# A change to a kernel

A Trainium2 kernel in raw Bass. Each change is traced through the code before it is run; then its result is given, and at the end why.

## The inputs

From the reference program:

~~~python
D_MODEL = 1024
BATCH = 1
SEQ = 256
DEPTH = 2
DEC_BATCH = 8
DEC_SEQ = 1
PAST_LEN = 1024
PAGE_SIZE = 128
HEAD_DIM = 64
DSWA_GROUPS = ((128, 1), (512, 4), (2048, 16))
HEADS_PER_GROUP = 2
A_HEADS = HEADS_PER_GROUP * len(DSWA_GROUPS)
A_WIDTH = A_HEADS * HEAD_DIM
A_OUT = HEADS_PER_GROUP * HEAD_DIM
CONV_WIDTH = 384
CONV_K = 3
C_HEADS = 4
C_DK = 64
C_DV = 64
C_WIDTH = C_HEADS * C_DK
CHUNK = 64
N_BRANCH = 3
D_FF = 4 * D_MODEL
ROPE_THETA = 10000.0
EPS = 1e-6
NEG_BIG = -1e30
LB_FLOOR = 1e-30
IN_COLS = 3 * A_WIDTH + 3 * CONV_WIDTH + 4 * C_WIDTH + N_BRANCH * D_MODEL
kernel_name = 'hybrid_dilated_conv_hgrn2_step'
_drawn_inputs = setup_inputs
def setup_inputs(seed: int = 0) -> dict:
    key = jax.random.key(seed)
    ks = jax.random.split(key, 24)
    d = D_MODEL
    def nrm(k, shape, scale=1.0):
        return jax.random.normal(k, shape, jnp.float32) * scale
    def kv_shape(win):
        return (DEPTH, DEC_BATCH, win, 2, HEADS_PER_GROUP, HEAD_DIM)
    return {
        'x_prompt': nrm(ks[0], (BATCH, SEQ, d)),
        'x_sample': nrm(ks[1], (DEC_BATCH, DEC_SEQ, d)),
        'cache_kv_w128': nrm(ks[2], kv_shape(DSWA_GROUPS[0][0])),
        'cache_kv_w512': nrm(ks[3], kv_shape(DSWA_GROUPS[1][0])),
        'cache_kv_w2048': nrm(ks[4], kv_shape(DSWA_GROUPS[2][0])),
        'state_conv': nrm(ks[5], (DEPTH, DEC_BATCH, CONV_K - 1, CONV_WIDTH)),
        'state_hgrn': nrm(ks[6], (DEPTH, DEC_BATCH, C_HEADS, C_DK, C_DV), 0.3),
        'w_in': nrm(ks[7], (DEPTH, d, IN_COLS), d ** -0.5),
        'b_gate': nrm(ks[8], (DEPTH, N_BRANCH * d), 0.1),
        'norm1': 1.0 + nrm(ks[9], (DEPTH, d), 0.05),
        'conv_w': nrm(ks[10], (DEPTH, CONV_K, CONV_WIDTH), CONV_K ** -0.5),
        'hgrn_lb': nrm(ks[11], (DEPTH, C_WIDTH), 0.5),
        'hgrn_norm': 1.0 + nrm(ks[12], (DEPTH, C_WIDTH), 0.05),
        'w_pa': nrm(ks[13], (DEPTH, A_OUT, d), A_OUT ** -0.5),
        'w_pb': nrm(ks[14], (DEPTH, CONV_WIDTH, d), CONV_WIDTH ** -0.5),
        'w_pc': nrm(ks[15], (DEPTH, C_WIDTH, d), C_WIDTH ** -0.5),
        'w_o': nrm(ks[16], (DEPTH, d, d), d ** -0.5),
        'norm2': 1.0 + nrm(ks[17], (DEPTH, d), 0.05),
        'w_up': nrm(ks[18], (DEPTH, d, D_FF), d ** -0.5),
        'w_down': nrm(ks[19], (DEPTH, D_FF, d), D_FF ** -0.5),
        'norm_f': 1.0 + nrm(ks[20], (d,), 0.05),
    }
def setup_inputs(seed=0):
    import zlib
    import numpy as np
    out = dict(_drawn_inputs(seed))
    spreads = {}
    factors = {'hgrn_norm': 2.861}
    for name, (base, spread) in spreads.items():
        noise = np.random.default_rng([zlib.crc32(name.encode()), seed]).standard_normal(out[name].shape)
        drawn = base * np.exp(spread * noise) if base else spread * noise
        out[name] = __import__('jax').numpy.asarray(drawn.astype(out[name].dtype))
    for name, factor in factors.items():
        out[name] = (out[name] * factor).astype(out[name].dtype)
    return out
~~~

## The kernel

This version passes the check below. Parts that the changes do not touch are left out, as marked.

~~~python
from contextlib import ExitStack
import numpy as np
import concourse.bass as bass
from concourse import mybir
F32 = mybir.dt.float32
F32R = mybir.dt.float32r
U32 = mybir.dt.uint32
ALU = mybir.AluOpType
ACT = mybir.ActivationFunctionType
AX_X = mybir.AxisListType.X
P = 128
D_MODEL, DEPTH, PROMPT, SAMPLES, PAST = 1024, 2, 256, 8, 1024
TOK = PROMPT + SAMPLES
KT = D_MODEL // P
HD = 64
HALF = P // 2
GROUPS = ((128, 1), (512, 4), (2048, 16))
NG = len(GROUPS)
# ... lines 19 to 26 left out
CT_Q, CT_K, CT_V, CT_HB, CT_GB, CT_GC, CT_CQ, CT_CF, CT_CI, CT_CO, CT_GATE = 0, 3, 6, 9, 12, 15, 18, 20, 22, 24, 26
N_GATE = 24
PAIR_ORDER = [10, 9, 11, 12, 0, 1, 2, 3, 4, 5, 6, 7, 8] + list(range(13, 25))
# ... lines 30 to 33 left out
U_IN, U_O, U_UP, U_DN, UNITS = 0, 58, 66, 98, 130
# ... lines 35 to 38 left out
UNIT_OF = {kind: u for u, kind in enumerate(UNIT_KINDS)}
O_IN, O_O, O_UP, O_DN, OUTS = 0, 50, 58, 90, 98
RING = 4
PAIRS = UNITS // 2
LEVELS = [1, 2, 4, 8, 16, 32, 64, 128]
TURNS = (
    ["norm1"]
# ... lines 46 to 54 stand in the diff
    + [f"branch {m} {j}" for m in range(KT) for j in range(3)]
    + ["norm2"]
)
TURN = {name: i for i, name in enumerate(TURNS)}
BANK_TURNS = [len(TURNS[b::4]) for b in range(4)]
OTHER_SIGNAL = {f"branch {m} 2" for m in range(KT)}
READY_TURNS = [sum(name not in OTHER_SIGNAL for name in TURNS[b::4]) for b in range(4)]
READY_INDEX = {name: sum(t not in OTHER_SIGNAL for t in TURNS[i % 4:i + 1:4]) for name, i in TURN.items()}
# ... lines 63 to 65 left out
K_ONE, K_ID, K_BLK, K_COS, K_SIN, K_DIAG, K_HSEL = 0, 128, 256, 384, 648, 912, 936
# ... lines 67 to 71 left out
def trunk(nc, io):
    with ExitStack() as ctx:
        def sb(name, shape, dt=F32, stack=ctx):
            return stack.enter_context(nc.sbuf_tensor(name, shape, dt))
        def sem(name):
            return ctx.enter_context(nc.semaphore(name))
# ... lines 78 to 92 left out
        tok_std = sb("tok_std", [P, 2, 3])
        rstd = sb("rstd", [P, TOK])
# ... lines 95 to 151 left out
        a_full = sb("a_full", [P, RING, TOK])
# ... lines 153 to 157 left out
        ident = consts[:, K_ID:K_ID + P]
        ones = consts[:, K_ONE:K_ONE + P]
# ... lines 160 to 164 left out
        main = [ctx.enter_context(nc.psum_tensor(f"main{i}", [P, 512], F32)) for i in range(4)]
# ... lines 166 to 170 left out
        piece_landed = [sem(f"piece_landed{i}") for i in range(6)]
# ... lines 172 to 239 left out
        mix_ready, mix_hi_ready, mix_lo_ready = sem("mix_ready"), sem("mix_hi_ready"), sem("mix_lo_ready")
        u_used = sem("u_used")
        a_hi_ready, a_ready = sem("a_hi_ready"), sem("a_ready")
# ... lines 243 to 249 stand in the diff
        def use_bank(pe, l, name):
            i = TURN[name]
# ... lines 252 to 255 left out
        def take(eng, l, name):
            b = TURN[name] % 4
            eng.wait_ge(bank_ready[b], l * READY_TURNS[b] + READY_INDEX[name])
            return small[b]
        def taken(ins, name):
            ins.then_inc(bank_taken[TURN[name] % 4], 1)
        def after_taken(eng, l, name):
            i = TURN[name]
            eng.wait_ge(bank_taken[i % 4], l * BANK_TURNS[i % 4] + i // 4 + 2)
        def wait_ends(eng):
            eng.sem_inc(waits_over, 1)
        def unit_done(eng, l, u):
            eng.wait_ge(w_used, l * UNITS + 4 + u + 1)
        def z_ready(eng, l, ct):
            eng.wait_ge(out_taken, l * OUTS + 4 + OUT_OF_CT[ct] + 1)
        def x_ready(eng, l, n, m=KT - 1):
            eng.wait_ge(out_taken, l * OUTS + 4 + (0, O_O + m + 1, O_DN + m + 1)[n])
        def stepper(eng, semaphore, l, total):
            count = [0]
            def step(ins):
                count[0] += 1
                ins.then_inc(semaphore, 1)
                eng.wait_ge(semaphore, l * total + count[0])
# ... lines 279 to 283 left out
        PIECES = [(0, slice(2 * i, 2 * i + 2)) for i in range(4)] + [(1, slice(4 * i, 4 * i + 4)) for i in range(2)]
        PIECE_DONE = {3: 2, 5: 4}
        def piece_source(i):
            p, ks = PIECES[i]
            first = PAIR_ORDER[p] * 2 * P
            return io["w_in"][bass.ds(0, 1), :, first:first + 2 * P].rearrange("a (k p) n -> p (a k) n", p=P)[:, ks, :]
        def piece_raw(i):
            p, ks = PIECES[i]
            return raw[:, raw_slot(p), ks, :]
        def piece_of(w, i):
            p, ks = PIECES[i]
            return w[:, 2 * p:2 * p + 2, ks, :].rearrange("p u k n -> p k u n")
        def square_of(k):
            return gates[:, 10 + k, :]
        def raw_landings(l, p):
            slots = [raw_slot(q) for q in range(PAIRS)]
# ... lines 300 to 305 stand in the diff
        block = ctx.enter_context(nc.Block())
        @block.sync
        def _(sp):
            for i in range(4):
                ks = slice(i * KT // 4, (i + 1) * KT // 4)
                sp.dma_start(x[:, ks, :], io["xT"].rearrange("(k p) t -> p k t", p=P)[:, ks, :]).then_inc(x_in[i], 16)
            def weights(p, src, first, k=KT):
                if first is not None:
                    sp.wait_ge(w_lo_ready, first)
# ... lines 315 to 318 left out
            def piece(i):
                sp.dma_start(piece_raw(i), piece_source(i)).then_inc(piece_landed[i], 16)
            def pair(l, p):
                first = l * UNITS + 2 * p
# ... lines 323 to 329 left out
            def store(dst, src, signal=stored):
                sp.dma_start(dst, src).then_inc(signal, 16)
# ... lines 332 to 339 left out
            sp.sem_inc(stored, 16)
            sp.sem_inc(states_stored, 16)
            sp.sem_inc(s_att_ready, 1)
            for l in range(DEPTH):
# ... lines 344 to 346 left out
                for p in range(ALONE // 2):
                    if l or p:
                        pair(l, p + 1)
                    if not l and p == 1:
                        sp.dma_start(hlb[:, :, :], io["hlb"]).then_inc(hlb_in, 16)
                        sp.dma_start(par[:, :, 0:C_LB], io["params"]).then_inc(params_in, 16)
# ... lines 353 to 361 left out
                    if p == 7:
                        for g, (win, dil) in enumerate(GROUPS):
                            n = min(BAND, PAST // dil)
                            rows = io[f"cache{g}"][bass.ds(l, 1)].rearrange("l b (n d) c -> n (l b) d c", d=dil)
                            sp.dma_start(k_cache[0:n, :, g, :], rows[BAND - n:BAND, :, 0, 0:P]).then_inc(keys_in, 16)
# ... lines 367 to 399 left out
                    if 14 <= p < 14 + NG:
# ... lines 401 to 403 left out
                        rows = io[f"cache{g}"][bass.ds(l, 1)].rearrange("l b (n d) c -> n (l b) d c", d=dil)
# ... lines 405 to 422 left out
                    if 17 <= p < 21:
                        for g, (win, dil) in enumerate(GROUPS):
                            n = (win - PROMPT) * ROW // (P * ZW)
                            part = range(n)[(p - 17) * 4:(p - 17) * 4 + 4] if win > PROMPT else ()
                            if part:
                                sp.dma_start(
# ... lines 429 to 431 left out
                                    zeros[:, :].unsqueeze(1).to_broadcast([P, len(part), ZW])).then_inc(shifted, 16)
# ... lines 433 to 465 left out
                with sp.Fori(0, 4) as i:
                    for kc in range(4):
                        p = U_DN // 2 + kc
                        weights(p, io["w_down"][bass.ds(l, 1), kc * D_MODEL:(kc + 1) * D_MODEL,
                                                   bass.ds(i * 2 * P, 2 * P)].rearrange(
# ... lines 471 to 480 stand in the diff
        @block.tensor
        def _(pe):
# ... lines 483 to 486 left out
            def first_units():
                for i, (p, ks) in enumerate(PIECES):
                    us, ks = (2 * p, 2 * p + 1), range(ks.start, ks.stop)
# ... lines 490 to 498 left out
                    for u in us:
                        for k in ks:
                            mm = pe.matmul(main[u][:, 0:TOK], w_lo[:, u, k, :], h_hi[:, k, :], start=False,
                                           stop=k == KT - 1)
                        if k == KT - 1:
                            mm.then_inc(w_used, 1)
# ... lines 505 to 528 left out
            def transposes(l, name, parts):
                bank = use_bank(pe, l, name)
                for col, src in parts:
                    k, n = src.shape[0], src.size() // src.shape[0]
                    mm = pe.transpose(bank[0:n, col:col + k], src, ident[0:k, 0:k])
                done(mm, name)
            def level(l, i):
# ... lines 536 to 540 left out
                def operands(hp, h):
                    rows = slice(h * HD, (h + 1) * HD)
# ... lines 543 to 552 left out
                for hp in range(2):
                    for tb in range(2 if i < 8 else 1):
                        for h in range(2):
# ... lines 556 to 561 left out
                            mm = pe.matmul(out, kk, qq, start=True, stop=True)
                            if hp == 1 and (i == 8 or tb == 1):
                                done(mm, f"level {i} {h}")
            def scores(l, j, gs):
                banks = [use_bank(pe, l, f"scores {h} {j}") for h in range(2)]
                qs, n = (slice(0, P), P) if j == 0 else (slice(P, 2 * P), PROMPT)
                for i, g in enumerate(gs):
                    for h in range(2):
                        rows = slice(h * HD, (h + 1) * HD)
                        mm = pe.matmul(banks[h][:, i * n:(i + 1) * n], z[rows, CT_Q + g, qs], z[rows, CT_K + g, 0:n],
                                       start=True, stop=True)
                        if g == gs[-1]:
                            done(mm, f"scores {h} {j}")
            def attend(l):
                pe.wait_ge(probs_t_ready, l * 5 + 5)
                bank = use_bank(pe, l, "attend")
                for g in range(NG):
                    for h in range(2):
                        rows = slice(h * HD, (h + 1) * HD)
                        pe.matmul(bank[rows, 0:P], kv_tm[:, 0, g, 1, rows], probs_t[:, h * 9 + g, :],
                                  start=g == 0, stop=g == NG - 1)
                for g in range(NG):
                    for tb in range(2):
                        for h in range(2):
                            rows = slice(h * HD, (h + 1) * HD)
                            mm = pe.matmul(bank[rows, P:2 * P], kv_tm[:, tb, g, 1, rows],
# ... lines 588 to 600 left out
            def between(l, u):
# ... lines 602 to 609 left out
                if u == 17:
# ... lines 611 to 614 left out
                    for hp in range(2):
                        for h in range(2):
                            rows = slice(h * HD, (h + 1) * HD)
                            c = hp * PROMPT
                            pe.matmul(bank[rows, c:c + P], v_tm[:, 0, hp, rows], att[:, h, hp * 2, :],
                                      start=True, stop=True)
                            pe.matmul(bank[rows, c + P:c + 2 * P], v_tm[:, 0, hp, rows], att_far[:, h, hp, :],
                                      start=True, stop=False)
                            mm = pe.matmul(bank[rows, c + P:c + 2 * P], v_tm[:, 1, hp, rows], att[:, h, hp * 2 + 1, :],
                                           start=False, stop=True)
                    done(mm, "recurrence")
# ... lines 626 to 632 stand in the diff
                        for h in range(2):
                            rows = slice(h * HD, (h + 1) * HD)
                            for tb in range(2):
                                mm = pe.matmul(bank[rows, hp * HD:(hp + 1) * HD], k_tm[:, tb, hp, rows],
                                               v_tm[:, tb, hp, rows], start=tb == 0, stop=tb == 1)
                    done(mm, "state")
# ... lines 639 to 651 stand in the diff
                    bank = use_bank(pe, l, "sample recurrence")
                    wait_ends(pe)
                    for hp in range(2):
                        for b in range(SAMPLES):
                            for h in range(2):
                                rows = slice(h * HD, (h + 1) * HD)
                                mm = pe.matmul(bank[rows, hp * SAMPLES + b:hp * SAMPLES + b + 1],
# ... lines 659 to 665 stand in the diff
                if u == 28:
                    pe.wait_ge(o_sq_ready, l + 1)
                    for hp in range(2):
# ... lines 669 to 681 stand in the diff
                    bank = use_bank(pe, l, name)
                    for g in range(NG):
                        pe.transpose(bank[0:16, g * P:g * P + P], sc[:, g, :, :].rearrange("p b h -> p (b h)"), ident)
                    for g in range(NG):
                        c = NG * P + g * SAMPLES
# ... lines 687 to 696 stand in the diff
                    for g in range(NG):
                        wait_ends(pe)
                        pe.transpose(bank[:, g * 16:g * 16 + 16], s_rows[:, g * P:g * P + P], ident[0:16, 0:16])
                    done(pe.matmul(bank[:, 64:64 + NG * SAMPLES], hsel, new_sc[:, :, :].rearrange("p g b -> p (g b)"),
                                   start=True, stop=True), name)
                if u == 37:
                    pe.wait_ge(s_probs_t, l + 1)
                    pe.wait_ge(values_in, l * NG * 16 + NG * 16)
                    name = "sample attend"
                    bank = use_bank(pe, l, name)
                    for c in range(2):
                        for g, (win, dil) in enumerate(GROUPS):
                            n = min(BAND, PAST // dil)
                            for j in range(4):
                                b = c * 4 + j
                                mm = pe.matmul(bank[j * 32:j * 32 + 2, c * P:c * P + P], pr_s[0:n, g, b, :],
# ... lines 713 to 722 left out
            for l in range(DEPTH):
                for u, (kind, n) in enumerate(UNIT_KINDS):
# ... lines 725 to 742 left out
                    for j, (k0, nk) in enumerate(BRANCHES):
# ... lines 744 to 746 left out
                        mm = unit(slot(l, u), bank, y_hi, y_lo, k0, nk, wk0=k0)
                        if j < 2:
                            done(mm, f"branch {n} {j}")
                    mm.then_inc(w_used, 1)
                early = KT - 3
                for ms, k0, nk in (((0, 1), 0, early), ((0, 1), early, KT - early), (range(2, KT), 0, KT)):
                    for m in ms:
# ... lines 754 to 758 left out
                        mm = unit(slot(l, u), main[bank_of(l, O_O + m)], mix_hi, mix_lo, k0, nk, wk0=k0, start=k0 == 0,
                                  stop=k0 + nk == KT, per_k=per_k)
                        if k0 + nk == KT:
                            mm.then_inc(w_used, 1)
# ... lines 763 to 790 left out
            token_blocks = (0, P, TOK - P)
            pe.wait_ge(sq_ready, DEPTH * 2 + 1)
            bank = use_bank(pe, DEPTH, TURNS[0])
# ... lines 794 to 807 stand in the diff
            def split_hi(l, u, k=KT, need=None, landed=None):
                act.wait_ge(raw_landed[raw_slot(u // 2)], (raw_landings(l, u // 2) if landed is None else landed) * 16)
                act.wait_ge(w_used, l * UNITS + u + 1 if need is None else need)
                act.activation(w_hi[:, slot(l, u), 0:k, :], raw_of(u, k), ACT.Copy).then_inc(w_hi_ready, 1)
            def piece_split_hi(i):
                act.wait_ge(piece_landed[i], 16)
                act.activation(piece_of(w_hi, i), piece_raw(i).rearrange("p k (u n) -> p k u n", u=2), ACT.Copy)\
# ... lines 815 to 818 left out
            def norm_hi(l, n, k):
# ... lines 820 to 824 left out
                act.activation(h_hi[:, k, :], x[:, k, :], ACT.Copy, scale=cur[:, g + k:g + k + 1]).then_inc(h_hi_ready, 1)
# ... lines 826 to 832 left out
            def copy_bank(l, name, dst, src_of, signal):
                bank = take(act, l, name)
                act.activation(dst, src_of(bank), ACT.Copy).then_inc(signal, 1)
            def between(l, u, step, freed):
# ... lines 837 to 851 left out
                for at, i0, i1, c0, c1 in ((12, 0, 2, 0, 4), (13, 2, 4, 0, 4), (14, 0, 4, 4, 6)):
                    if u == at:
                        z_ready(act, l, CT_Q + c1 - 1)
                        for i in range(i0, i1):
                            own, other = (slice(n * HD // 2, (n + 1) * HD // 2) for n in (i, i ^ 1))
                            act.activation(swapped_qk[own, c0:c1, :], z[other, CT_Q + c0:CT_Q + c1, :], ACT.Copy)\
# ... lines 858 to 862 left out
                        freed(f"level 8 {h}", far_ready, 2 * l + h + 1)
                if u == 18:
# ... lines 865 to 871 stand in the diff
                    freed("state", state_p_ready, l + 1)
                if u == 20:
                    act.wait_ge(stored, l * STORES * 16 + 16)
# ... lines 875 to 887 stand in the diff
                        freed(f"kv T {g}", kv_tm_ready, NG * l + g + 1)
                if u == 26:
# ... lines 890 to 896 left out
                if u == 28:
                    act.wait_ge(probs_ready, l + 1)
                    for h in range(2):
                        act.activation(probs[:, h, 0:NG * P], probs[:, h, 0:NG * P], ACT.Copy, scale=stat[:, h, 0:1])
                        ins = act.activation(probs[:, h, NG * P:9 * P], probs[:, h, NG * P:9 * P], ACT.Copy,
                                             scale=stat[:, h, 1:2])
                    ins.then_inc(weighed, 1)
                if u == 29:
                    for hp in range(2):
                        copy = f"head norm {hp}"
                        bank = take(act, l, copy)
# ... lines 908 to 914 stand in the diff
                            copy_bank(l, f"probs T {i}", probs_t[:, 4 * i:4 * i + nb, :].rearrange("p b c -> p (b c)"),
                                      lambda b: b[:, 0:nb * P], probs_t_ready)
                            freed(f"probs T {i}", probs_t_ready, l * 5 + i + 1)
# ... lines 918 to 921 left out
                if u == 37:
                    act.wait_ge(yb_ready, l + 1)
                    act.activation(y_hi[:, 1:4, :], z[:, CT_GB:CT_GB + 3, :], ACT.Copy).then_inc(y_hi_ready, 1)
                    act.wait_ge(yc_ready, 2 * l + 2)
                    act.activation(y_hi[:, 4:6, :], o_c[:, :, :], ACT.Copy).then_inc(y_hi_ready, 1)
                if u == 38:
                    copy_bank(l, "sample attend", s_att[:, :], lambda b: b[:, 0:2 * P], s_att_ready)
                    freed("sample attend", s_att_ready, l + 2)
                if u == 41:
                    act.wait_ge(ya_ready, l * 2 + 2)
# ... lines 932 to 940 stand in the diff
            act.wait_ge(gain_in, 16)
            for l in range(DEPTH):
# ... lines 943 to 946 left out
                if l == 0:
# ... lines 948 to 955 left out
                    act.dma_start(consts[:, K_ID:NCONST], io["consts"][:, K_ID:NCONST]).then_inc(consts_in, 16)
                    act.dma_start(levels[:, :], io["levels"]).then_inc(levels_in, 16)
# ... lines 958 to 962 left out
                    act.dma_start(bands[:, :], io["bands"]).then_inc(bands_in, 16)
# ... lines 964 to 970 left out
                for u, (kind, n) in enumerate(UNIT_KINDS):
                    if u == 8:
                        act.wait_ge(layer_params, l + 1)
                    if kind == "in":
                        between(l, n, step, freed)
                        first, gates_done = gates_done, max(gates_done, min(3 * (n - 34), n - 26))
# ... lines 977 to 988 left out
                    if kind == "br":
                        act.wait_ge(mix_ready, l * KT + n + 1)
                        act.activation(mix_hi[:, n, :], mix[:, n % 2, :], ACT.Copy).then_inc(mix_hi_ready, 1)
# ... lines 992 to 995 left out
                with act.Fori(0, FT // 4) as i:
                    for j in range(4):
                        act.wait_ge(out_taken, l * OUTS + i * 4 + 4 + O_UP + j + 1)
                        act.wait_ge(a_ready, l * FT + i * 4 + j + 1)
                        act.activation(a_full[:, j, :], u_relu[:, j, :], ACT.Square).then_inc(u_used, 1)
                        act.wait_ge(u_used, l * FT + i * 4 + j + 5)
                        act.activation(a_hi[:, bass.ds(i * 4 + j, 1), :].rearrange("p a t -> p (a t)"),
                                       a_full[:, j, :], ACT.Copy).then_inc(a_hi_ready, 1)
# ... lines 1004 to 1015 left out
            for k in range(KT):
                x_ready(act, DEPTH - 1, 2, k)
                act.activation((u_relu, a_full)[k // RING][:, k % RING, :], x[:, k, :], ACT.Copy, scale=cur[:, C_G1 + k:C_G1 + k + 1])\
                   .then_inc(x_scaled, 1)
# ... lines 1020 to 1025 stand in the diff
                dve.wait_ge(w_hi_ready, l * UNITS + u + 1 if ready is None else ready)
                dve.tensor_tensor(w_lo[:, slot(l, u), 0:k, :], raw_of(u, k), w_hi[:, slot(l, u), 0:k, :].bitcast(F32),
                                  ALU.subtract).then_inc(w_lo_ready, 1)
            def piece_split_lo(i):
                dve.wait_ge(piece_hi, i + 1)
                dve.tensor_tensor(piece_of(w_lo, i), piece_raw(i).rearrange("p k (u n) -> p k u n", u=2),
# ... lines 1032 to 1035 left out
            def norm_lo(l, n, k):
                g = (C_G1, C_G2, C_G1)[n]
                dve.wait_ge(h_hi_ready, l * 2 * KT + n * KT + k + 1)
                dve.scalar_tensor_tensor(h_lo[:, k, :], x[:, k, :], cur[:, g + k:g + k + 1],
                                         h_hi[:, k, :].bitcast(F32), ALU.mult, ALU.subtract).then_inc(h_ready, 1)
# ... lines 1041 to 1044 left out
            def evacuate(l, o):
# ... lines 1046 to 1048 left out
                dve.tensor_tensor(dst, main[bank_of(l, o)][:, 0:TOK], rstd[:, :], ALU.mult).then_inc(out_taken, 1)
# ... lines 1050 to 1082 left out
            for l in range(DEPTH):
# ... lines 1084 to 1109 left out
                def mask_scores(j):
                    at, n = ((0, NG * P), (NG * P, 2 * PROMPT), (NG * P + 2 * PROMPT, PROMPT))[j]
# ... lines 1112 to 1157 left out
                for at, (kind, u) in enumerate(UNIT_KINDS):
                    if kind == "br":
# ... lines 1160 to 1163 left out
                        for j in range(3):
# ... lines 1165 to 1170 left out
                            dve.tensor_tensor(gated[:, m % 2, j, :], bank[:, 0:TOK], gates[:, BRANCH_GATE[j] * KT + m, :],
                                              ALU.mult).then_inc(bank_taken[TURN[name] % 4], 1)
# ... lines 1173 to 1202 left out
                    if u == 17:
                        dve.wait_ge(v_rows_in, (l * 2 + 2) * 16)
                        ks = kg[:, :, PROMPT:TOK].rearrange("p h b -> p b h")
                        dve.tensor_tensor(kv_outer, kv_outer, ks.unsqueeze(3).to_broadcast([P, SAMPLES, 2, HD]), ALU.mult)\
                           .then_inc(outer_ready, 1)
                        dve.tensor_tensor(z[:, CT_Q:CT_V, :], z[:, CT_Q:CT_V, :], swapped_qk, ALU.add).then_inc(roped, 1)
                    if u == 18:
                        bank = take(dve, l, "recurrence")
                        dve.wait_ge(silu_ready, l + 1)
                        dve.tensor_copy(o_c[:, :, 0:PROMPT], bank[:, :].rearrange("p (h t) -> p h t", h=2))\
# ... lines 1213 to 1224 stand in the diff
                        dve.reduce_max(stat[:, :, 1:2], probs[:, :, NG * P:9 * P], AX_X, negate=True).then_inc(maxed, 1)
                    if u == 25:
                        bank = take(dve, l, "sample recurrence")
# ... lines 1228 to 1230 left out
                        dve.sem_inc(bank_taken[TURN["sample recurrence"] % 4], 1)
# ... lines 1232 to 1237 left out
                        if u == 26 + NG:
                            ins.then_inc(s_scored, 1)
                    if u in (30, 31):
# ... lines 1241 to 1252 stand in the diff
                            new_sc[:, :, :].rearrange("p g b -> p (g b)"), bank[0:16, NG * P:NG * P + NG * SAMPLES],
                            SCALE, diag, ALU.mult, ALU.mult))
                        dve.sem_inc(bank_taken[TURN["sample scores T"] % 4], 1)
                        step(dve.reduce_sum(s_rows[:, NG * P:NG * P + NG], new_sc[:, :, :], AX_X))
                        dve.reduce_max(s_stat[:, 0:1], s_rows[:, :], AX_X, negate=True).then_inc(s_rows_ready, 1)
                    if u == 34:
# ... lines 1259 to 1261 left out
                        dve.tensor_tensor(new_sc[:, :, :], diag.rearrange("p (g b) -> p g b", g=NG),
                                          s_rows[:, NG * P:NG * P + NG].unsqueeze(2).to_broadcast([16, NG, SAMPLES]),
                                          ALU.mult).then_inc(s_probs, 1)
                    if u == 35:
                        dve.wait_ge(o_scaled, l + 1)
                        for hp in range(2):
                            dve.scalar_tensor_tensor(o_c[:, hp, :], o_c[:, hp, :],
                                                     cur[:, C_HN + hp:C_HN + hp + 1], z[:, CT_CO + hp, :],
                                                     ALU.mult, ALU.mult).then_inc(yc_ready, 1)
                    if u == 36:
# ... lines 1272 to 1277 left out
                        dve.sem_inc(bank_taken[TURN["sample probs T"] % 4], 1)
# ... lines 1279 to 1285 left out
                    if u == 40:
                        bank = take(dve, l, "sample attend T")
                        for h in range(2):
                            rows = slice(h * HD, (h + 1) * HD)
# ... lines 1290 to 1293 left out
                        dve.sem_inc(bank_taken[TURN["sample attend T"] % 4], 1)
# ... lines 1295 to 1324 left out
                with dve.Fori(0, FT // 4) as i:
                    for j in range(4):
                        dve.wait_ge(w_used, l * UNITS + i * 4 + 4 + U_UP + j + 1)
                        dve.wait_ge(u_used, l * FT + i * 4 + j + 1)
                        dve.scalar_tensor_tensor(u_relu[:, j, :], main[bank_of(l, O_UP + j)][:, 0:TOK], 0.0, rstd[:, :],
                                                 ALU.max, ALU.mult).then_inc(out_taken, 1)
# ... lines 1331 to 1333 left out
                        at = bass.ds(i * 4 + j, 1)
# ... lines 1335 to 1352 left out
            dve.wait_ge(out_taken, DEPTH * OUTS + 4)
            dve.tensor_tensor(rstd[:, :], x[:, KT - 1, :], x[:, KT - 1, :], ALU.mult).then_inc(last_square, 1)
# ... lines 1355 to 1361 stand in the diff
        @block.gpsimd
        def _(pool):
            def squares(step, norm, ready, previous, n=KT):
                for k in range(n):
                    ready(k)
                    if k == 0:
                        previous()
                        step(pool.tensor_tensor(sq_sum[:, :], x[:, k, :], x[:, k, :], ALU.mult))
# ... lines 1370 to 1381 left out
            pool.memset(ones, 1.0).then_inc(ones_set, 1)
# ... lines 1383 to 1390 left out
            for l in range(DEPTH):
# ... lines 1392 to 1418 left out
                pool.tensor_tensor(q_lv[:, 1, :, :], kg[:, :, 0:PROMPT], suf_f[:, :, :], ALU.mult).then_inc(final_keys, 1)
# ... lines 1420 to 1429 left out
                for h in range(2):
                    rows = slice(h * HD, (h + 1) * HD)
# ... lines 1432 to 1442 left out
                pool.tensor_tensor(z[:, CT_CF:CT_CF + 2, :], o_c[:, :, :], o_c[:, :, :], ALU.mult).then_inc(o_sq_ready, 1)
                z_ready(pool, l, CT_GC + 2)
                pool.wait_ge(stored, l * STORES * 16 + 16)
# ... lines 1446 to 1462 left out
                pool.tensor_tensor(z[:, CT_GB:CT_GB + 3, :], z[:, CT_GB:CT_GB + 3, :], z[:, CT_GC:CT_GC + 3, :],
                                   ALU.mult).then_inc(yb_ready, 1)
                pool.wait_ge(o_inv, 2 * l + 2)
                pool.tensor_tensor(o_c[:, :, :], o_c[:, :, :], z[:, CT_CI:CT_CI + 2, :], ALU.mult).then_inc(o_scaled, 1)
# ... lines 1467 to 1480 left out
                mix_half(KT - 2)
                squares(step, 1, lambda m: x_ready(pool, l, 1, m), lambda: take(pool, l, "norm1"))
# ... lines 1483 to 1488 stand in the diff
    c[:, K_ONE:K_ONE + P] = 1.0
    for head in range(2):
        r = slice(head * HD, (head + 1) * HD)
# ... lines 1492 to 1521 left out
def kernel(x_prompt, x_sample, cache_kv_w128, cache_kv_w512, cache_kv_w2048, state_conv, state_hgrn,
# ... lines 1523 to 1553 left out
    io = {n: nc.dram_tensor(f"in_{n}", a.shape, mybir.dt.from_np(a.dtype), kind="ExternalInput").ap()
          for n, a in arrays.items()}
    io |= {n: nc.dram_tensor(f"out_{n}", s, F32, kind="ExternalOutput").ap() for n, s in outs.items()}
    io["v_scratch"] = nc.dram_tensor("v_scratch", (SAMPLES, 2 * P), F32, kind="Internal").ap()
    io["q_scratch"] = nc.dram_tensor("q_scratch", (SAMPLES, NG * P), F32, kind="Internal").ap()
# ... lines 1559 to 1567 left out
~~~

## The check

Each version is built for the chip and then run in the instruction-level simulator with its race detector on. The run must end, and the outputs must be finite and agree with the reference within bounds. A version can fail by a data race, a semaphore race, a deadlock, NaN or inf, wrong values, a read of memory that it has not written, or a refusal by the build. The simulator fills memory that was never written with NaN and refuses most reads of bytes that still belong to an earlier tile. The race detector takes semaphore waits and drains, with what follows from them, as order. Queue order serves between TensorE's matmuls and transposes, except in the row-tile case below; on another engine it does not order a compute instruction's write after an earlier compute instruction's read, whatever the distance. It also counts as data races, when nothing orders them, two engines on one PSUM bank and 32-partition quadrant, reads included; two matmuls from different row tiles of one tiling mode into one bank and quadrant; and two Pool instructions in which different Q7 cores both read or both write the same 16 partitions, the cores being counted from each operand's start partition. A wait on an engine's compute instruction covers its earlier compute instructions. Most reads of SBUF or PSUM bytes last written under another tensor's name are refused, padding included.

## Change 1, to the kernel above

~~~diff
--- before.py
+++ after.py
@@ -46,9 +46,10 @@
     + ["values T", "sample values T"]
     + [f"level {i} {h}" for i in range(9) for h in range(2)]
     + ["recurrence", "decayed keys T", "state"]
-    + ["sample q T", "sample kv T 0", "sample kv T 1"]
-    + ["scores 0 0", "scores 1 0", "scores 0 1", "scores 1 1", "scores 0 2", "scores 1 2"]
-    + ["sample recurrence", "kv T 0", "kv T 1", "kv T 2"]
+    + ["sample q T", "scores 0 0", "scores 1 0"]
+    + ["sample kv T 0", "sample kv T 1", "scores 0 1", "scores 1 1"]
+    + ["scores 0 2", "scores 1 2", "kv T 0"]
+    + ["sample recurrence", "kv T 1", "kv T 2"]
     + ["head norm 0", "head norm 1"]
     + [f"probs T {i}" for i in range(5)]
     + ["sample scores T", "attend", "sample probs T", "sample attend", "sample attend T"]
@@ -243,7 +244,8 @@
         states_stored = sem("states_stored")
         stored = sem("stored")
         shifted = sem("shifted")
-        y_out = sem("y_out")
+        y_out, y_out_pool = sem("y_out"), sem("y_out_pool")
+        inverse_copied = sem("inverse_copied")
         x_scaled = sem("x_scaled")
         last_square = sem("last_square")
         waits_over = sem("waits_over")
@@ -300,6 +302,9 @@
             return l * slots.count(raw_slot(p)) + slots[:p + 1].count(raw_slot(p)) - (raw_slot(p) in (raw_slot(0), raw_slot(1)))
         def raw_of(u, k=KT):
             return raw[:, raw_slot(u // 2), 0:k, (u % 2) * P:(u % 2) * P + P]
+        def store_y(eng, i):
+            ks = slice(i * KT // 4, (i + 1) * KT // 4)
+            eng.dma_start(io["yT"].rearrange("(k p) t -> p k t", p=P)[:, ks, :], x[:, ks, :]).then_inc(stored, 16)
         STORES, STATE_STORES = 10, 6
         WARM = 12
         SHIFTS = 56
@@ -471,10 +476,9 @@
                             "a (k p) n -> p (a k) n", p=P), l * UNITS + i * 8 + 2 * p + 2)
                         if kc < 3:
                             shift(l, 2, i * 2 + kc % 2, 512 + kc // 2 * 512, 512)
-            for i in range(4):
-                ks = slice(i * KT // 4, (i + 1) * KT // 4)
+            for i in (0, 2):
                 sp.wait_ge(y_out, i + 1)
-                store(io["yT"].rearrange("(k p) t -> p k t", p=P)[:, ks, :], x[:, ks, :])
+                store_y(sp, i)
             sp.wait_ge(stored, 16 + DEPTH * STORES * 16 + 4 * 16)
             sp.wait_ge(states_stored, 16 + DEPTH * STATE_STORES * 16)
             sp.wait_ge(shifted, DEPTH * SHIFTS * 16)
@@ -626,7 +630,7 @@
                     pe.wait_ge(final_keys, l + 1)
                     transposes(l, "decayed keys T", [((tb * 2 + hp) * P, q_lv[:, 1, hp, tb * P:tb * P + P])
                                                      for tb in range(2) for hp in range(2)])
-                if u == 18:
+                if u == 19:
                     pe.wait_ge(k_tm_ready, l + 1)
                     bank = use_bank(pe, l, "state")
                     for hp in range(2):
@@ -639,13 +643,15 @@
                 if u == 19:
                     pe.wait_ge(roped, l + 1)
                     transposes(l, "sample q T", [(g * P, z[:, CT_Q + g, PROMPT:TOK]) for g in range(NG)])
-                if u == 20:
+                if u == 19:
+                    scores(l, 0, range(NG))
+                if u == 21:
                     z_ready(pe, l, CT_V + 2)
                     kvs = [z[:, (CT_K, CT_V)[kv] + g, PROMPT:TOK] for g in range(NG) for kv in range(2)]
                     transposes(l, "sample kv T 0", [(i * P, s) for i, s in enumerate(kvs[0:4])])
                     transposes(l, "sample kv T 1", [(i * P, s) for i, s in enumerate(kvs[4:6])])
-                for j, gs in enumerate((range(NG), (0, 1), (2,))):
-                    if u == 21 + j:
+                for at, j, gs in ((21, 1, (0, 1)), (23, 2, (2,))):
+                    if u == at:
                         scores(l, j, gs)
                 if u == 24:
                     pe.wait_ge(state_s_ready, l + 1)
@@ -659,7 +665,7 @@
                                                state_s[rows, b, hp, :], z[rows, CT_CQ + hp, PROMPT + b:PROMPT + b + 1],
                                                start=True, stop=True)
                     done(mm, "sample recurrence")
-                for at, g in ((24, 0), (26, 1), (26, 2)):
+                for at, g in ((23, 0), (28, 1), (28, 2)):
                     if u == at:
                         transposes(l, f"kv T {g}", [((tb * 2 + kv) * P, z[:, (CT_K, CT_V)[kv] + g, tb * P:tb * P + P])
                                                     for tb in range(2) for kv in range(2)])
@@ -669,13 +675,13 @@
                         bank = use_bank(pe, l, f"head norm {hp}")
                         done(pe.matmul(bank[:, 0:TOK], blk, z[:, CT_CF + hp, :], start=True, stop=True),
                              f"head norm {hp}")
-                for at, first, end in ((29, 0, 2), (30, 2, 4), (31, 4, 5)):
+                for at, first, end in ((30, 0, 4), (32, 4, 5)):
                     if u == at:
                         pe.wait_ge(weighed, l + 1)
                         for i in range(first, end):
                             transposes(l, f"probs T {i}", [((b % 4) * P, probs[:, b // 9, b % 9 * P:b % 9 * P + P])
                                                            for b in range(4 * i, min(4 * i + 4, 18))])
-                if u == 31:
+                if u == 32:
                     pe.wait_ge(s_scored, l + 1)
                     pe.wait_ge(q_heads_ready, l + 1)
                     name = "sample scores T"
@@ -687,10 +693,9 @@
                         mm = pe.matmul(bank[0:16, c:c + SAMPLES], q_heads[:, g, :, :].rearrange("p b h -> p (b h)"),
                                        z[:, CT_K + g, PROMPT:TOK], start=True, stop=True)
                     done(mm, name)
-                if u == 33:
+                if u == 35:
                     pe.wait_ge(kv_tm_ready, l * NG + NG)
                     attend(l)
-                if u == 35:
                     pe.wait_ge(s_probs, l + 1)
                     name = "sample probs T"
                     bank = use_bank(pe, l, name)
@@ -794,14 +799,18 @@
             for b, t in enumerate(token_blocks):
                 pe.matmul(bank[:, b:b + 1], sq_sum[:, t:t + P], ones[:, 0:1], start=b == 0, stop=False)
             pe.wait_ge(last_square, 1)
-            for b, t in enumerate(token_blocks):
-                mm = pe.matmul(bank[:, b:b + 1], rstd[:, t:t + P], ones[:, 0:1], start=False, stop=b == 2)
+            rows = slice(P - 32, P)
+            pe.matmul(bank[rows, 2:3], rstd[:, TOK - 32:TOK], ones[:, 0:1], start=False, stop=False)
+            for b in range(2):
+                mm = pe.matmul(bank[:, b:b + 1], rstd[:, b * P:b * P + P], ones[:, 0:1], start=False, stop=b == 1)
             done(mm, TURNS[0])
             pe.wait_ge(lb_step, 8)
             bank = use_bank(pe, DEPTH, TURNS[1])
-            for b, c, n in ((0, 0, P), (1, 0, P), (2, P - SAMPLES, SAMPLES)):
-                mm = pe.matmul(bank[:, b * P:b * P + n], tok_std[:, 1, b:b + 1].to_broadcast([P, P]),
-                               ident[:, c:c + n], start=True, stop=True)
+            for b in range(2):
+                pe.matmul(bank[:, b * P:b * P + P], tok_std[:, 1, b:b + 1].to_broadcast([P, P]), ident,
+                          start=True, stop=True)
+            mm = pe.matmul(bank[:, 2 * P:TOK], tok_std[rows, 1, 2:3].to_broadcast([32, P]),
+                           ident[rows, P - SAMPLES:P], start=True, stop=True)
             done(mm, TURNS[1])
         @block.scalar
         def _(act):
@@ -865,7 +874,7 @@
                     copy_bank(l, "decayed keys T", k_tm[:, :, :, :].rearrange("p t h c -> p (t h c)"),
                               lambda b: b[:, :], k_tm_ready)
                     freed("decayed keys T", k_tm_ready, l + 1)
-                if u == 19:
+                if u == 20:
                     act.wait_ge(states_stored, l * STATE_STORES * 16 + 16)
                     copy_bank(l, "state", state_p[:, :, :].rearrange("p h c -> p (h c)"),
                               lambda b: b[:, 0:2 * HD], state_p_ready)
@@ -875,13 +884,13 @@
                     copy_bank(l, "sample q T", q_s[:, :, :].rearrange("p g c -> p (g c)"),
                               lambda b: b[0:SAMPLES, 0:NG * P], q_s_ready)
                     freed("sample q T", q_s_ready, l + 1)
-                if u == 21:
+                if u == 22:
                     for i, gs in ((0, slice(0, 2)), (1, slice(2, 3))):
                         n = 2 * P * (gs.stop - gs.start)
                         copy_bank(l, f"sample kv T {i}", kv_s[:, gs, :, :].rearrange("p g k c -> p (g k c)"),
                                   lambda b: b[0:SAMPLES, 0:n], kv_s_ready)
                         freed(f"sample kv T {i}", kv_s_ready, 2 * l + i + 1)
-                for at, g in ((25, 0), (27, 1), (27, 2)):
+                for at, g in ((24, 0), (29, 1), (29, 2)):
                     if u == at:
                         copy_bank(l, f"kv T {g}", kv_tm[:, :, g, :, :],
                                   lambda b: b[:, :].rearrange("p (t k c) -> p t k c", t=2, k=2), kv_tm_ready)
@@ -908,7 +917,7 @@
                         act.activation(z[:, CT_CI + hp, :], bank[:, 0:TOK], ACT.Sqrt, bias=eps[:, 0:1])\
                            .then_inc(o_std, 1)
                         freed(copy, o_std, 2 * l + hp + 1)
-                for at, first, end in ((30, 0, 2), (31, 2, 4), (32, 4, 5)):
+                for at, first, end in ((31, 0, 4), (33, 4, 5)):
                     if u == at:
                         for i in range(first, end):
                             nb = min(4, 18 - 4 * i)
@@ -932,9 +941,8 @@
                     act.activation(y_hi[:, 0, :], y_a[:, :], ACT.Copy).then_inc(y_hi_ready, 1)
             def square(k):
                 act.activation(square_of(k), x[:, k, :], ACT.Square).then_inc(squared, 1)
-            act.dma_start(piece_raw(0), piece_source(0)).then_inc(piece_landed[0], 16)
             act.dma_start(cur[:, C_G1:C_G1 + KT], io["gain0"]).then_inc(gain_in, 16)
-            for i in range(1, 3):
+            for i in range(3):
                 act.dma_start(piece_raw(i), piece_source(i)).then_inc(piece_landed[i], 16)
             act.wait_ge(setup_done, 1)
             act.activation(std_probe[:, :], eps[:, :], ACT.Sqrt)
@@ -1020,6 +1028,11 @@
             bank = take(act, DEPTH, TURNS[0])
             act.activation(tok_std[:, 0, :], bank[:, 0:3], ACT.Sqrt, bias=eps[:, 0:1],
                            scale=1.0 / D_MODEL).then_inc(std_ready, 1)
+            bank = take(act, DEPTH, TURNS[1])
+            act.activation(rstd[:, :], bank[:, 0:TOK], ACT.Copy).then_inc(inverse_copied, 1)
+            for i in (1, 3):
+                act.wait_ge((y_out, y_out_pool)[i // 3], (2, 1)[i // 3])
+                store_y(act, i)
         @block.vector
         def _(dve):
             def split_lo(l, u, k=KT, ready=None):
@@ -1213,12 +1226,12 @@
                            .then_inc(o_ready, 1)
                         dve.wait_ge(o_ready, 2 * l + 1)
                         dve.sem_inc(bank_taken[TURN["recurrence"] % 4], 1)
-                    if u == 22:
+                    if u == 20:
                         dve.wait_ge(bands_in, 16)
                         dve.wait_ge(k_tm_ready, l + 1)
                         mask_scores(0)
                         dve.reduce_max(stat[:, :, 0:1], probs[:, :, 0:NG * P], AX_X, negate=True).then_inc(maxed, 1)
-                    if u == 23:
+                    if u == 22:
                         mask_scores(1)
                     if u == 24:
                         mask_scores(2)
@@ -1241,12 +1254,12 @@
                         hp = u - 30
                         dve.wait_ge(o_std, 2 * l + hp + 1)
                         dve.reciprocal(z[:, CT_CI + hp, :], z[:, CT_CI + hp, :]).then_inc(o_inv, 1)
-                    if u == 34:
+                    if u == 36:
                         bank = take(dve, l, "attend")
                         dve.tensor_copy(y_a[:, 0:PROMPT], bank[:, 0:PROMPT]).then_inc(ya_ready, 1)
                         dve.wait_ge(ya_ready, 2 * l + 1)
                         dve.sem_inc(bank_taken[TURN["attend"] % 4], 1)
-                    if u == 32:
+                    if u == 33:
                         bank = take(dve, l, "sample scores T")
                         dve.tensor_scalar(s_rows[:, 0:NG * P], bank[0:16, 0:NG * P], SCALE, None, ALU.mult)
                         step(dve.scalar_tensor_tensor(
@@ -1355,7 +1368,7 @@
             dve.wait_ge(std_ready, DEPTH * 2 + 1)
             dve.reciprocal(tok_std[:, 1, :], tok_std[:, 0, :]).then_inc(lb_step, 1)
             bank = take(dve, DEPTH, TURNS[1])
-            for k in range(0, KT, 2):
+            for k in range(0, KT - 2, 2):
                 dve.wait_ge(x_scaled, k + 2)
                 dve.tensor_tensor(x[:, k:k + 2, :], (u_relu, a_full)[k // RING][:, k % RING:k % RING + 2, :],
                                   bank[:, 0:TOK].unsqueeze(1).to_broadcast([P, 2, TOK]), ALU.mult).then_inc(y_out, 1)
@@ -1483,6 +1496,10 @@
                 squares(step, 2, lambda m: x_ready(pool, l, 2, m), lambda: take(pool, l, "norm2"),
                         KT - 1 if l == DEPTH - 1 else KT)
                 check_steps(2 if l == DEPTH - 1 else 0)
+            pool.wait_ge(inverse_copied, 1)
+            pool.wait_ge(x_scaled, KT)
+            pool.tensor_tensor(x[:, KT - 2:KT, :], a_full[:, RING - 2:RING, :],
+                               rstd[:, :].unsqueeze(1).to_broadcast([P, 2, TOK]), ALU.mult).then_inc(y_out_pool, 1)
 def constants():
     c = np.zeros((P, NCONST), np.float32)
     c[:, K_ID:K_ID + P] = np.eye(P)
~~~

### Trace

1. The diff, hunk by hunk.
- TURNS: entries 24 to 36 reordered; bank is index % 4.
- New semaphores `y_out_pool`, `inverse_copied`.
- `store_y(eng, i)`: stores `x[:, 2i:2i+2, :]`, increments `stored` by 16.
- SP stores only i = 0, 2, after `y_out >= i + 1`.
- PE moves: state 18→19, scores 0 to 19, sample kv T and scores 1 to 21, scores 2 and kv T 0 to 23, kv T 1/2 to 28, probs T to 30/32, sample scores T to 32, attend to 35.
- PE tail: the `rstd` sum for column 2 uses 32 columns into partitions 96..127; the broadcast of column 2 uses a K=32 matmul on rows 96..127.
- ACT moves: state 20, sample kv T 22, kv T 24/29, probs T 31/33; gain DMA issued first.
- ACT tail: copies bank `TURNS[1]` into `rstd`, stores i = 1, 3.
- DVE moves: mask_scores 20/22, sample scores T 33, attend 36; tail loop shortened to k = 0, 2, 4.
- Pool tail: writes `x[:, 6:8, :]` from `a_full[:, 2:4, :]` and `rstd`.

2. TURNS against PE issue order. Indices: norm1 0, values T 1, sample values T 2, levels 3..20, recurrence 21, decayed keys T 22, state 23, sample q T 24, scores 0 0 / 1 0 at 25, 26, sample kv T 27, 28, scores j=1 29, 30, scores j=2 31, 32, kv T 0 33, sample recurrence 34, kv T 1/2 35, 36, head norm 37, 38, probs T 39..43, sample scores T 44, attend 45, sample probs T 46. PE issues u=19: 23, 24, 25, 26; u=21: 27..30; u=23: 31, 32, 33; u=24: 34; u=28: 35..38; u=30: 39..42; u=32: 43, 44; u=35: 45, 46. Does any bank see its turns out of order? The issue order equals the list order, so each bank's counts rise as `READY_INDEX` expects.

3. Can a turn block on a release that comes later? The body of `use_bank` is left out; by `after_taken`, turn i follows the release of turn i−4. Turn 27 (PE 21) needs 23, freed by ACT at 20. Turn 28 needs 24, ACT 20. Turns 29, 30 need 25, 26, DVE 20. Turns 31, 32 (PE 23) need 27, 28, ACT 22. Turn 33 needs 29, DVE 22. Turns 35, 36 (PE 28) need DVE 24. Turn 37 needs 33, ACT 24; 38 needs 34, DVE 25. Turns 39..42 (PE 30) need 35..38, all ACT 29, and `weighed` from ACT 28. Turns 43, 44 (PE 32) need ACT 31. Turn 45 (PE 35) needs 41, ACT 31, and `kv_tm_ready >= 3l + 3`, reached at ACT 29. Turn 46 needs `s_probs` from DVE 34. Every release comes from a consumer step numbered below the PE step that needs it, so no cycle forms in the printed lines. The first PE waits for u=17 and the waits inside `mask_scores` are left out.

4. Scores moved to u=19. They read `z[rows, CT_Q + g]` and `z[rows, CT_K + g]`; `pe.wait_ge(roped, l + 1)` stands just above in the same step, and `roped` follows the DVE add over `z[:, CT_Q:CT_V, :]`. Closed. DVE's "attend" copy at 36 still waits `ya_ready >= 2l + 1` as the first increment; the second producer is in lines left out.

5. PE tail, first bank (`TURNS[0]`, bank 0). The `sq_sum` matmuls write columns 0, 1, 2 on all 128 partitions, `start` only on b=0; the others meet cleared bits and overwrite. Column 2 holds tokens 136..263, so partitions 96..127 hold tokens 232..263. The new matmul takes `rstd[:, 232:264]`, M=32, into partitions 96..127: the same tokens, adding on set bits. Partitions 0..95 of column 2 lack the last square but are finite and no longer used: the second stage reads `tok_std[96:128, 1, 2]` and `ident[96:128, 120:128]`, picking partitions 120..127, tokens 256..263. The values agree. The second stage's operands start at partition 96 on both sides, and the new `rstd` matmul's output starts at 96 for the column tile, as the Trainium skill's TensorE page requires of tile positions.

6. Row tiles in bank 1. The K=32 matmul at row 96 writes columns 256..263 of the bank that two K=128 matmuls wrote. The check counts different row tiles of one tiling mode; here the modes differ (128 rows against 32), and only one 32-row matmul enters the bank. Its `start=True` clears bits only, and nothing accumulates afterwards. Not counted on the check's wording.

7. Readers of bank `TURNS[1]` (index 1, `small[1]`). PE ends with `done(mm, TURNS[1])`. DVE: `bank = take(dve, DEPTH, TURNS[1])`, then for k = 0, 2, 4 `dve.wait_ge(x_scaled, k + 2)` and a `tensor_tensor` reading `bank[:, 0:TOK]` on 128 partitions. ACT, new: `bank = take(act, DEPTH, TURNS[1])`, then `act.activation(rstd[:, :], bank[:, 0:TOK], ACT.Copy)`. Both `take` calls wait on the same `bank_ready[1]` value. Is one read ordered after the other?
- DVE after ACT: the loop waits only on `x_scaled` at 2, 4, 6. Those increments come from ACT's eight scaling activations, which stand before the `tok_std` Sqrt and before the copy; a wait on them covers earlier ACT work, not the copy. DVE never waits on `inverse_copied`; only Pool does.
- ACT after DVE: before the copy ACT waits on `bank_ready[1]` alone; its first wait on `y_out >= 2` comes after the copy. `bank_ready[1]` follows `lb_step >= 8`, the reciprocal, which precedes the DVE reads.
The tail of both engines is printed without gaps at these points. The two reads cover 264 fp32 columns of one bank in all four quadrants, released by the same increment. The Trainium skill's PSUM page states that a ScalarE read with a VectorE read on one bank and quadrant raises a collision, and the check counts it as a data race, reads included. This is an unordered pair on every schedule.

8. ACT's write of `rstd`. Earlier readers are PE's matmuls in bank 0, which precede `done(mm, TURNS[1])` in PE order; the earlier writer is DVE's square, waited on by PE through `last_square`. The `take` covers both. Pool reads `rstd` after `inverse_copied >= 1`, which closes that side.

9. Pool's write of `x[:, 6:8, :]`. For k = 6, `k // RING = 1`, `k % RING = 2`: `a_full[:, 2:4, :]`, matching. `x_scaled >= 8` covers ACT's reads of x[6], x[7]. DVE's read of x[7] for `last_square` is covered through PE, `bank_ready[1]` and `inverse_copied`. Pool's own read of x[6] in `squares` is stepped and fed the `sq_ready` chain. All operands are SBUF, legal for Pool.

10. Stores. `y_out` reaches 1, 2, 3 for k = 0, 2, 4. SP: i=0 at 1, i=2 (x[4:6]) at 3. ACT: i=1 has `i // 3 = 0`, `y_out >= 2`, x[2:4]; i=3 has `y_out_pool >= 1`, x[6:8]. Four increments of 16 still meet `16 + 2*10*16 + 64 = 400`, which needs every store. The reordered start-up DMAs keep their own semaphores.

11. Weighing. The reordering in the layers shows no printed fault; the tile positions at partition 96 and the mixed-mode matmuls of step 6 are only minor risks. The ACT and DVE reads of `small[1]` in step 7 have no order in either direction, whatever the schedule. The forecast is a data race, a PSUM bank conflict in the final norm.

Verdict before the run: it fails with a data race (chance of passing: 4 in 100).

### Result

The version failed with a data race.

~~~text
PsumBankConflict: PSUM bank conflict (core 0): DVE READ(small1) and the earlier Activation READ(small1) both use PSUM bank 5, partitions 0-31, and nothing orders them: the earlier instruction is Activation instruction #605 and engine DVE is only synchronized with Activation instructions through #604.
Prior Instruction I-7493 : ACT Activation wait:S[bank_ready1]>=35 out=[dt.float32@rstd_set:[[264, 128], [1, 264]]] in=[dt.float32@small1_set:[[512, 128], [1, 264]], 0, 1, 0] func=ActivationFunctionType.Copy  update:S[inverse_copied]++1
Current Instruction I-9021 : DVE TensorTensor wait:S[x_scaled]>=2 out=[dt.float32@x_set:[[2112, 128], [1, 528]]] in=[dt.float32@u_relu_set:[[1056, 128], [1, 528]], dt.float32@small1_set:[[512, 128], [0, 2], [1, 264]]] op=AluOpType.mult  update:S[y_out]++1
~~~

## Trying a fix

Step 7 found this fault. Bank 5 is `small1`; #605 is ACT's `rstd` copy, after `bank_ready1` 35 = 2 * 17 + 1. DVE's k = 0 multiply waits for `x_scaled` 2 and reaches ACT only through #604, so it needs `inverse_copied` before its first bank read.

~~~diff
--- before.py
+++ after.py
@@ -1369,4 +1369,5 @@
             dve.reciprocal(tok_std[:, 1, :], tok_std[:, 0, :]).then_inc(lb_step, 1)
             bank = take(dve, DEPTH, TURNS[1])
+            dve.wait_ge(inverse_copied, 1)
             for k in range(0, KT - 2, 2):
                 dve.wait_ge(x_scaled, k + 2)
~~~

The wait puts all three DVE bank reads after ACT's copy. No cycle arises: the copy needs `bank_ready1` from PE, whose `lb_step` input DVE gives before the new wait, and ACT waits for `y_out` only after copying. Counts stay the same. What remains is a second fault in Pool's last multiply or the four output stores, whose printed waits hold, or wrong values from the partition-96 matmuls; both look unlikely. Chance of passing: 90 in 100.

The patched version passed the check.

The run confirms that one `inverse_copied` wait orders ScalarE's copy before VectorE's three reads of the bank and uncovers no further fault; nothing was run on a chip. It cures the fault and keeps the whole change. "needs `inverse_copied`" is too narrow: a ScalarE wait on `y_out >= 3` before the copy would order the pair as well, in the other direction.

## Why change 1 failed

The rule comes from the Trainium skill's page "PSUM — Partial Sum Buffer": two engines that access one bank and 32-partition quadrant at the same time collide, reads included. Before the change VectorE was the bank's sole reader in that turn, so its `take` sufficed. A chip would be harmed whenever the reads overlap: that page reports status 1004 and mostly wrong read data (not run for this kernel).

The trace in hindsight. Step 7 decided it, naming the pair and testing both directions of order. Step 1 wrongly lists scores 2 among PE's moves: the old `u == 21 + j` already gave 23 for `j` = 2. This has no bearing on the fault.

The patched version keeps the partition-96 matmuls and the reordered `TURNS`, so the doubts of steps 3, 5 and 6 are settled for build and checker, not for the chip. Step 3 rested on the left-out `use_bank` and `mask_scores`, step 4 on the unseen second `ya_ready` producer, and step 9 on the left-out part of `squares`. The patched version also keeps the copy into `rstd`, the Pool write and the four stores, so steps 8, 9 and 10 hold in its run, though none of these hunks was run alone.

To carry over. When a change adds a reader of a PSUM bank on a second engine, check that a wait, or a chain of waits through other engines, orders the two reads wherever they share a bank and quadrant. A shared wait on the producer's semaphore orders neither read after the other, and reads that overlap there in time collide.
